# A change to a kernel

A Trainium2 kernel in Tile. Each change is traced through the code before it is run; then its result is given, and at the end why.

## The inputs

From the reference program:

~~~python
D_MODEL = 1024
BATCH = 1
SEQ = 512
DEPTH = 2
DA_HEADS = 4
DA_QK_DIM = 64
DA_V_DIM = 2 * DA_QK_DIM
DA_QK_WIDTH = DA_HEADS * 2 * DA_QK_DIM
DA_WIDTH = DA_HEADS * DA_V_DIM
ROPE_THETA = 500000.0
ROT_DIM = DA_QK_DIM // 4
Q_BLOCK = 128
HG_HEADS = 4
HG_K_DIM = 128
HG_V_DIM = 128
HG_K_WIDTH = HG_HEADS * HG_K_DIM
HG_V_WIDTH = HG_HEADS * HG_V_DIM
HG_CHUNK = 64
FFN_HIDDEN = -(-8 * D_MODEL // (3 * 256)) * 256
NORM_EPS = 1e-6
IN_SIZES = (DA_QK_WIDTH, DA_QK_WIDTH, DA_WIDTH,
            HG_K_WIDTH, HG_K_WIDTH, HG_K_WIDTH, HG_V_WIDTH, HG_V_WIDTH,
            D_MODEL, D_MODEL)
IN_WIDTH = sum(IN_SIZES)
kernel_name = "hybrid_diffattn_hgrn2_gated_encoder"
_drawn_inputs = setup_inputs
def setup_inputs(seed: int = 0) -> dict:
    key = jax.random.key(seed)
    ks = jax.random.split(key, 18)
    nrm = jax.random.normal
    f32 = jnp.float32
    x = nrm(ks[0], (BATCH, SEQ, D_MODEL), f32)
    offset = jax.random.randint(ks[1], (BATCH, 1), 0, 1024, dtype=jnp.int32)
    positions = offset + jnp.arange(SEQ, dtype=jnp.int32)[None, :]
    w_in = nrm(ks[2], (DEPTH, D_MODEL, IN_WIDTH), f32) * D_MODEL ** -0.5
    da_lambda = nrm(ks[3], (DEPTH, 4, DA_QK_DIM), f32) * 0.1
    da_norm = 1.0 + 0.02 * nrm(ks[4], (DEPTH, DA_WIDTH), f32)
    hg_lb_logits = 0.5 * nrm(ks[5], (2, DEPTH, HG_K_WIDTH), f32)
    hg_norm = 1.0 + 0.02 * nrm(ks[6], (DEPTH, HG_V_WIDTH), f32)
    w_a = nrm(ks[7], (DEPTH, DA_WIDTH, D_MODEL), f32) * DA_WIDTH ** -0.5
    w_b = nrm(ks[8], (DEPTH, HG_V_WIDTH, D_MODEL), f32) * HG_V_WIDTH ** -0.5
    w_o = nrm(ks[9], (DEPTH, D_MODEL, D_MODEL), f32) * D_MODEL ** -0.5
    attn_norm = 1.0 + 0.02 * nrm(ks[10], (DEPTH, D_MODEL), f32)
    ffn_norm = 1.0 + 0.02 * nrm(ks[11], (DEPTH, D_MODEL), f32)
    w_gate = nrm(ks[12], (DEPTH, D_MODEL, FFN_HIDDEN), f32) * D_MODEL ** -0.5
    w_up = nrm(ks[13], (DEPTH, D_MODEL, FFN_HIDDEN), f32) * D_MODEL ** -0.5
    w_down = nrm(ks[14], (DEPTH, FFN_HIDDEN, D_MODEL), f32) * FFN_HIDDEN ** -0.5
    final_norm = 1.0 + 0.02 * nrm(ks[15], (D_MODEL,), f32)
    return {"x": x, "positions": positions, "w_in": w_in, "da_lambda": da_lambda,
            "da_norm": da_norm, "hg_lb_logits": hg_lb_logits, "hg_norm": hg_norm,
            "w_a": w_a, "w_b": w_b, "w_o": w_o, "attn_norm": attn_norm,
            "ffn_norm": ffn_norm, "w_gate": w_gate, "w_up": w_up, "w_down": w_down,
            "final_norm": final_norm}
def setup_inputs(seed=0):
    import zlib
    import numpy as np
    out = dict(_drawn_inputs(seed))
    spreads = {}
    factors = {'da_norm': 4.741, 'hg_norm': 6.614, 'ffn_norm': 2.972, 'final_norm': 2.865}
    for name, (base, spread) in spreads.items():
        noise = np.random.default_rng([zlib.crc32(name.encode()), seed]).standard_normal(out[name].shape)
        drawn = base * np.exp(spread * noise) if base else spread * noise
        out[name] = __import__('jax').numpy.asarray(drawn.astype(out[name].dtype))
    for name, factor in factors.items():
        out[name] = (out[name] * factor).astype(out[name].dtype)
    return out
~~~

## The kernel

This version passes the check below.

~~~python
import math
from contextlib import ExitStack
import concourse.bass as bass
import concourse.tile as tile
from concourse import mybir
from concourse.masks import make_identity
from concourse._compat import with_exitstack
F32 = mybir.dt.float32
F32R = mybir.dt.float32r
I32 = mybir.dt.int32
I8 = mybir.dt.int8
AF = mybir.ActivationFunctionType
ALU = mybir.AluOpType
AX = mybir.AxisListType
PSUM = bass.MemoryType.PSUM
P = 128
D = 1024
DC = D // P
T = 512
TC = T // P
LAYERS = 2
HEADS = 4
FFN = 2816
FC = FFN // P
EPS = 1e-6
THETA = 500000.0
ROT = 16
FAC = 4
A_Q, A_K, A_V, B_Q, B_FF, B_FB, B_I, B_G, G_A, G_B = (
    0, 512, 1024, 1536, 2048, 2560, 3072, 3584, 4096, 5120)
V_ATT, V_FFN, V_DA, V_HG, V_LB = 0, 16, 32, 40, 48
def _bits(x, n):
    m, e = math.frexp(x)
    return math.ldexp(math.floor(m * (1 << n)), e - n)
@with_exitstack
def kernel_body(
    ctx: ExitStack,
    tc: tile.TileContext,
    x: bass.AP,
    small: bass.AP,
    positions: bass.AP,
    w_in: bass.AP,
    da_lambda: bass.AP,
    w_a: bass.AP,
    w_b: bass.AP,
    w_o: bass.AP,
    w_gate: bass.AP,
    w_up: bass.AP,
    w_down: bass.AP,
    final_norm: bass.AP,
    out: bass.AP,
):
    nc = tc.nc
    PE, DVE, ACT, POOL = nc.tensor, nc.vector, nc.scalar, nc.gpsimd
    load = nc.sync.dma_start
    urgent = tc.high_priority
    def act(o, i, func, bias=None, scale=None, accum=None):
        kw = {}
        if bias is not None:
            kw["bias"] = bias
        if scale is not None:
            kw["scale"] = scale
        if accum is not None:
            kw["accum_out"] = accum
        return ACT.activation(o, i, func, **kw)
    def tt(o, a, b, op):
        return DVE.tensor_tensor(o, a, b, op)
    def stt(o, a, s, b, op0, op1):
        return DVE.scalar_tensor_tensor(o, a, s, b, op0, op1)
    def tsc(o, a, s1, s2, op0, op1=None):
        if op1 is None:
            return DVE.tensor_scalar(o, a, s1, None, op0)
        return DVE.tensor_scalar(o, a, s1, s2, op0, op1)
    def split_act(src, hi, lo):
        return ACT.copy(hi, src), tt(lo, src, hi.bitcast(F32), ALU.subtract)
    def behind(ins, other):
        tc.add_manual_dep(ins.ins, other.ins.name,
                          mybir.DependencyInfo(mybir.DependencyClass.NoSync, mybir.DependencyReason.DATA),
                          reason="keep the tensor engine from waiting")
    cp = ctx.enter_context(tc.tile_pool(name="const", bufs=1))
    wp = ctx.enter_context(tc.tile_pool(name="wraw", bufs=2))
    hp = ctx.enter_context(tc.tile_pool(name="wsplit", bufs=3))
    pm = ctx.enter_context(tc.tile_pool(name="pmain", bufs=4, space=PSUM))
    pside = ctx.enter_context(tc.tile_pool(name="pside", bufs=4, space=PSUM))
    sm = ctx.enter_context(tc.tile_pool(name="small", bufs=2))
    def bank(name="s"):
        return pside.tile([P, T], F32, tag="s", name=name)
    def mbank(name="m"):
        return pm.tile([P, T], F32, tag="m", name=name)
    ident = cp.tile([P, P], F32, name="ident")
    make_identity(nc, ident)
    ones = cp.tile([P, P], F32, name="ones")
    DVE.memset(ones, 1.0)
    ones_r = cp.tile([P, P], F32R, name="ones_r")
    DVE.tensor_copy(ones_r, ones)
    eps = cp.tile([P, 1], F32, name="eps")
    DVE.memset(eps, EPS)
    one = cp.tile([P, 1], F32, name="one")
    DVE.memset(one, 1.0)
    seg = cp.tile([P, 8 * 65], F32, name="seg")
    DVE.memset(seg, 1.0)
    DVE.memset(seg.rearrange("p (b c) -> p b c", c=65)[:, :, 0:1], 0.0)
    masks = cp.tile([P, 5, P], I8, name="masks")
    vecs = cp.tile([P, 64], F32, name="vecs")
    cos = cp.tile([P, TC, 8], F32, name="cos")
    sin = cp.tile([P, TC, 8], F32, name="sin")
    dcoef = cp.tile([P, LAYERS, 2], F32, name="dcoef")
    lbt = cp.tile([P, 8], F32, name="lbt")
    ln1m = cp.tile([P, 8], F32, name="ln1m")
    dgain = cp.tile([P, 8], F32, name="dgain")
    xT = cp.tile([P, DC, T], F32, name="xT")
    hh = cp.tile([P, DC, T], F32R, tag="hh", name="hh")
    hl = cp.tile([P, DC, T], F32R, tag="hl", name="hl")
    rbc = cp.tile([P, T], F32, name="rbc")
    rcol = cp.tile([P, TC], F32, name="rcol")
    rcol8 = cp.tile([P, TC], F32, name="rcol8")
    sacc = cp.tile([P, T], F32, name="sacc")
    ready = {}
    def normed(src, c, gain):
        hi = act(hh[:, c, :], src, AF.Copy, scale=gain)
        return hi, stt(hl[:, c, :], src, gain, hh[:, c, :].bitcast(F32), ALU.mult, ALU.subtract)
    def squares(c, first):
        if first:
            act(sacc, xT[:, c, :], AF.Square)
        else:
            sq = sm.tile([P, T], F32, tag="sq", name="sq")
            act(sq, xT[:, c, :], AF.Square)
            tt(sacc, sacc, sq, ALU.add)
    def absorb(c, gain, first):
        normed(xT[:, c, :], c, gain)
        squares(c, first)
    def rsqrt_mean(o, ps, n):
        act(o, ps, AF.Ln, bias=eps, scale=1.0 / n)
        return act(o, o, AF.Exp, scale=-0.5)
    def row_scale(cols):
        sh = sm.tile([P, T], F32R, tag="sqh", name="sqh", bufs=1)
        sl = sm.tile([P, T], F32R, tag="sql", name="sql", bufs=1)
        _, mark = split_act(sacc, sh, sl)
        ps = bank("ssx")
        behind(PE.matmul(ps, ones_r, sh, start=True, stop=False), mark)
        PE.matmul(ps, ones_r, sl, start=False, stop=True)
        done = rsqrt_mean(rbc, ps, D)
        if cols:
            pt = bank("rt")
            for i in range(TC):
                PE.transpose(pt[:, i * P:(i + 1) * P], rbc[:, i * P:(i + 1) * P], ident)
            DVE.tensor_copy(rcol, pt.rearrange("p (i c) -> p i c", c=P)[:, :, 0])
            tsc(rcol8, rcol, 0.125, None, ALU.mult)
        return done
    def wload(src):
        _, k, c = src.shape
        raw = wp.tile([P, 2048], F32, tag="raw", name="raw")
        v = raw[:, :k * c].rearrange("p (k c) -> p k c", c=c)
        load(v, src)
        return v
    def wsplit(v):
        _, k, c = v.shape
        hi = hp.tile([P, 1024], F32R, tag="hi", name="hi")[:, :k * c].rearrange("p (k c) -> p k c", c=c)
        lo = hp.tile([P, 1024], F32R, tag="lo", name="lo")[:, :k * c].rearrange("p (k c) -> p k c", c=c)
        split_act(v, hi, lo)
        return hi, lo
    def rows(w, k0, nk, c0, n):
        return w[k0 * P:(k0 + nk) * P, c0:c0 + n].rearrange("(k p) c -> p k c", p=P)
    def mm3(ps, lh, ll, rh, rl, start, stop):
        PE.matmul(ps, lh, rh, start=start, stop=False)
        PE.matmul(ps, lh, rl, start=False, stop=False)
        PE.matmul(ps, ll, rh, start=False, stop=stop)
    def project_fm(w, cols, evac, k=DC, ah=None, al=None):
        ah = hh if ah is None else ah
        al = hl if al is None else al
        width = 2048 // k
        i = 0
        while i < len(cols):
            n = 1
            parts = ready.pop(cols[i], None)
            if parts is None:
                while n * P < width and i + n < len(cols) and cols[i + n] == cols[i] + n * P:
                    n += 1
                with urgent():
                    raw = wload(rows(w, 0, k, cols[i], n * P))
            for j in range(n):
                with urgent():
                    wh, wl = parts or wsplit(raw[:, :, j * P:(j + 1) * P])
                ps = mbank()
                for c in range(k):
                    mm3(ps, wh[:, c, :], wl[:, c, :], ah[:, c, :], al[:, c, :], c == 0, c == k - 1)
                with urgent():
                    evac(i + j, ps)
            i += n
    def project_tm(w, c0, evac):
        ps = [mbank() for _ in range(TC)]
        for g in range(2):
            with urgent():
                raw = wload(rows(w, 4 * g, 4, c0, 512))
            for s in range(2):
                with urgent():
                    wh, wl = wsplit(raw[:, 2 * s:2 * s + 2, :])
                for t in range(TC):
                    for j in range(2):
                        c = 4 * g + 2 * s + j
                        tok = slice(t * P, (t + 1) * P)
                        mm3(ps[t], hh[:, c, tok], hl[:, c, tok], wh[:, j, :], wl[:, j, :],
                            c == 0, c == DC - 1)
        for t in range(TC):
            with urgent():
                evac(t, ps[t])
    lnexp = ACT.preload_act_table_set("natural_log_exp_and_others")
    for j in range(5):
        b = 1 << j
        m = masks[:, j, :]
        POOL.memset(m, 1)
        POOL.affine_select(out=m, in_=m, pattern=[[-b, P // b], [0, b]], base=0, channel_multiplier=1,
                           compare_op=ALU.is_ge, fill=0)
        POOL.affine_select(out=m, in_=m, pattern=[[b, P // b], [0, b]], base=b - 1, channel_multiplier=-1,
                           compare_op=ALU.is_ge, fill=0)
    with tc.tile_pool(name="init", bufs=1, reuse_waits="tile") as ip:
        posi = ip.tile([P, TC], I32, name="posi")
        lam = ip.tile([P, 512], F32, name="lam")
        chunks = lambda c, n: load(xT[:, c:c + n, :], x[c * P:(c + n) * P, :].rearrange("(c p) t -> p c t", p=P))
        scale = lambda c, n: norms.extend(normed(xT[:, i, :], i, vecs[:, V_ATT + i:V_ATT + i + 1])
                                          for i in range(c, c + n))
        norms = []
        with urgent():
            ACT.dma_start(vecs, small)
            first = [wp.tile([P, 2048], F32, tag="raw", name="raw")[:, :DC * P].rearrange("p (k c) -> p k c", c=P)
                     for _ in range(2)]
            chunks(0, 1)
            load(first[0][:, 0:4, :], rows(w_in[0], 0, 4, B_FF + 0 * P, P))
            load(first[0][:, 4:8, :], rows(w_in[0], 4, 4, B_FF + 0 * P, P))
            chunks(1, 2)
            chunks(3, 2)
            load(first[1][:, 0:8, :], rows(w_in[0], 0, 8, B_FF + 1 * P, P))
            chunks(5, 3)
            load(posi, positions.rearrange("o (c p) -> p (o c)", p=P))
        load(lam, da_lambda.rearrange("l a b -> (l a b)").unsqueeze(0).to_broadcast([P, 512]))
        with urgent():
            for i in range(2):
                ready[B_FF + i * P] = [hp.tile([P, 1024], F32R, tag=tag, name=tag).rearrange("p (k c) -> p k c", c=P)
                                       for tag in ("hi", "lo")]
            def split(i, k0, n):
                hi, lo = ready[B_FF + i * P]
                k = slice(k0, k0 + n)
                norms.append(split_act(first[i][:, k, :], hi[:, k, :], lo[:, k, :]))
            split(0, 0, 4)
            scale(0, 1)
            scale(1, 1)
            split(0, 4, 4)
            scale(2, 2)
            split(1, 0, 4)
            scale(4, 2)
            split(1, 4, 4)
            scale(6, 2)
            for a, b in zip(norms, norms[1:]):
                for j in range(2):
                    behind(b[j], a[j])
        with tc.issue_after(norms[-1][1].ins):
            for c in range(DC):
                squares(c, c == 0)
        with tc.issue_after(norms[-1][1].ins):
            lv = lam.rearrange("p (g j e) -> p g j e", j=2, e=64)
            lp = ip.tile([P, 4, 64], F32, name="lp")
            tt(lp, lv[:, :, 0, :], lv[:, :, 1, :], ALU.mult)
            ls = ip.tile([P, 4], F32, name="ls")
            DVE.tensor_reduce(ls, lp, AX.X, ALU.add)
            act(ls, ls, AF.Exp)
            for l in range(LAYERS):
                lam_init = 0.8 - 0.6 * math.exp(-0.3 * l)
                DVE.memset(dcoef[:, l, 0:1], 1.0)
                tt(dcoef[:, l, 1:2], ls[:, 2 * l + 1:2 * l + 2], ls[:, 2 * l:2 * l + 1], ALU.subtract)
                tsc(dcoef[:, l, 1:2], dcoef[:, l, 1:2], -lam_init, None, ALU.add)
                tsc(dgain[:, 4 * l:4 * l + 4], vecs[:, V_DA + 4 * l:V_DA + 4 * l + 4],
                    1.0 - lam_init, None, ALU.mult)
            lg = vecs[:, V_LB:V_LB + 16].rearrange("p (d l h) -> p d l h", d=2, l=2)
            sme = ip.tile([P, 2, 2, 4], F32, name="sme")
            smx = ip.tile([P, 2, 4], F32, name="smx")
            tt(smx, lg[:, :, 0, :], lg[:, :, 1, :], ALU.max)
            for l in range(2):
                tt(sme[:, :, l, :], lg[:, :, l, :], smx, ALU.subtract)
            sme_f = sme.rearrange("p d l h -> p (d l h)")
            act(sme_f, sme_f, AF.Exp)
            tt(smx, sme[:, :, 0, :], sme[:, :, 1, :], ALU.add)
            smx_f = smx.rearrange("p d h -> p (d h)")
            DVE.reciprocal(smx_f, smx_f)
            for l in range(2):
                tt(sme[:, :, l, :], sme[:, :, l, :], smx, ALU.mult)
            lbv = lbt.rearrange("p (d h) -> p d h", d=2)
            tt(lbv, sme[:, :, 0, :], sme[:, :, 1, :], ALU.add)
            tt(lbv, lbv, sme[:, :, 0, :], ALU.subtract)
            act(ln1m, lbt, AF.Ln, bias=one, scale=-1.0)
            scaled_in = row_scale(True)
            sins = []
            invf = ip.tile([P, 8], F32, name="invf")
            for i in range(8):
                DVE.memset(invf[:, i:i + 1], THETA ** (-2.0 * i / ROT))
            posf = ip.tile([P, TC], F32, name="posf")
            DVE.tensor_copy(posf, posi)
            ang = ip.tile([P, TC, 8], F32, name="ang")
            tt(ang, posf.unsqueeze(2).to_broadcast([P, TC, 8]),
               invf.unsqueeze(1).to_broadcast([P, TC, 8]), ALU.mult)
            ang = ang.rearrange("p a b -> p (a b)")
            magic = 1.5 * 2.0 ** 23
            tau = 2.0 * math.pi
            c1 = _bits(tau, 8)
            c2 = _bits(tau - c1, 8)
            c3 = _bits(tau - c1 - c2, 8)
            c4 = tau - c1 - c2 - c3
            lim = 3.1415925
            for dst, quarter in ((sin, 0.0), (cos, 0.25)):
                n = ip.tile([P, 32], F32, tag="n", name="n")
                nh = ip.tile([P, 32], F32, tag="nh", name="nh")
                r = ip.tile([P, 32], F32, tag="r", name="r")
                tsc(n, ang, 1.0 / tau, quarter, ALU.mult, ALU.add)
                tsc(n, n, magic, None, ALU.add)
                tsc(n, n, -magic, None, ALU.add)
                tsc(nh, n, 1.0 / 256, magic, ALU.mult, ALU.add)
                tsc(nh, nh, -magic, 256.0, ALU.add, ALU.mult)
                tt(n, n, nh, ALU.subtract)
                stt(r, nh, -c1, ang, ALU.mult, ALU.add)
                for part, c in ((n, c1), (nh, c2), (n, c2), (nh, c3), (n, c3), (nh, c4), (n, c4)):
                    stt(r, part, -c, r, ALU.mult, ALU.add)
                if quarter:
                    tsc(r, r, 0.5 * math.pi, None, ALU.add)
                tsc(r, r, lim, -lim, ALU.min, ALU.max)
                with tc.issue_after(scaled_in.ins):
                    sins.append(act(dst.rearrange("p a b -> p (a b)"), r, AF.Sin))
            with tc.issue_after(sins[-1].ins):
                lnexp = ACT.preload_act_table_set("natural_log_exp_and_others")
    def sigmoid(v):
        act(v, v, AF.Exp, scale=-1.0)
        act(v, v, AF.Ln, bias=one)
        return act(v, v, AF.Exp, scale=-1.0)
    def head_squares(ps):
        sq = sm.tile([P, T], F32, tag="sq", name="hsq")
        act(sq, ps, AF.Square)
        sh = sm.tile([P, T], F32R, tag="sqh", name="sqh", bufs=1)
        sl = sm.tile([P, T], F32R, tag="sql", name="sql", bufs=1)
        first = ACT.copy(sh, sq)
        tt(sl, sq, sh.bitcast(F32), ALU.subtract)
        return (ps, sq, sh, sl), first
    def head_norm(ps, sq, sh, sl, gain, mark):
        ss = bank("hss")
        mm = PE.matmul(ss, ones_r, sh, start=True, stop=False)
        if mark is not None:
            behind(mm, mark)
        PE.matmul(ss, ones_r, sl, start=False, stop=True)
        rsqrt_mean(sq, ss, P)
        stt(sq, ps, gain, sq, ALU.mult, ALU.mult)
        return sq
    def hgrn_head(l, h, q, z, sg, vB, oh, ol, hgp):
        flat = lambda v: v.rearrange("p d c -> p (d c)")
        blocks = lambda v: v.rearrange("p (b c) -> p b c", c=64)
        lk = hgp.tile([P, 2, T], F32, tag="lk", name="lk")
        cum = hgp.tile([P, 2, 8, 65], F32, tag="cum", name="cum")
        DVE.memset(cum[:, :, :, 0:1], 0.0)
        g16 = cum.rearrange("p d b c -> p (d b) c")[:, :, 1:65]
        lk16, z16 = blocks(flat(lk)), blocks(flat(z))
        act(lk, z, AF.Abs)
        act(lk, lk, AF.Exp, scale=-1.0)
        act(lk, lk, AF.Ln, bias=one)
        if l == 0:
            stt(g16, z16, 0.0, lk16, ALU.min, ALU.subtract)
            tt(lk16, g16, z16, ALU.subtract)
        else:
            stt(flat(lk), flat(z), 0.0, flat(lk), ALU.min, ALU.subtract)
            for d in range(2):
                col = slice(4 * d + h, 4 * d + h + 1)
                tsc(lk[:, d, :], lk[:, d, :], ln1m[:, col], None, ALU.add)
            act(g16, lk16, AF.Exp)
            for d in range(2):
                col = slice(4 * d + h, 4 * d + h + 1)
                act(cum[:, d, :, 1:65], cum[:, d, :, 1:65], AF.Ln, bias=lbt[:, col])
            tt(g16, g16, lk16, ALU.max)
            tt(lk, lk, z, ALU.subtract)
        kk = z
        act(kk, lk, AF.Exp)
        k0, k1 = kk[:, 0, :], kk[:, 1, :]
        tt(k0, k0, k1, ALU.add)
        ev = lambda v, i: v.rearrange("p b (c two) -> p b c two", two=2)[:, :, :, i]
        tt(ev(blocks(k1), 1), ev(blocks(lk[:, 0, :]), 0), ev(cum[:, 0, :, 1:65], 1), ALU.add)
        tt(ev(blocks(k1), 0), ev(blocks(lk[:, 1, :]), 1), ev(cum[:, 1, :, 1:65], 0), ALU.add)
        act(k1, k1, AF.Exp)
        tt(kk, kk, q.unsqueeze(1).to_broadcast([P, 2, T]), ALU.mult)
        for d in range(2):
            row = cum[:, d].rearrange("p b c -> p (b c)")
            DVE.tensor_tensor_scan(row, seg, row, 0.0, ALU.mult, ALU.add)
        cf, cb, xb = cum[:, 0, :, 1:65], cum[:, 1, :, 1:65], cum[:, 1, :, 0:64]
        af, ab = blocks(lk[:, 0, :]), blocks(lk[:, 1, :])
        tt(af, af, cf, ALU.subtract)
        tt(ab, ab, xb, ALU.add)
        tot = cum[:, :, :, 64]
        pre = sm.tile([P, 2, 4, 2], F32, tag="pre", name="pre")
        suf = sm.tile([P, 2, 4, 2], F32, tag="suf", name="suf")
        dec = sm.tile([P, 2, 4], F32, tag="dec", name="dec")
        t2 = tot.rearrange("p d (b two) -> p d b two", two=2)
        DVE.memset(pre[:, :, :, 0], 0.0)
        DVE.tensor_copy(pre[:, :, :, 1], t2[:, :, :, 0])
        DVE.tensor_copy(suf[:, :, :, 1], t2[:, :, :, 1])
        tt(suf[:, :, :, 0], t2[:, :, :, 0], t2[:, :, :, 1], ALU.add)
        act(dec, suf[:, :, :, 0], AF.Exp)
        def chunk_states(d):
            f = hgp.tile([P, 2, T], F32, tag="fac", name="fs", bufs=FAC)
            early, late = slice(0, 6), slice(2, 8)
            span = lambda v, r: v[:, d].rearrange("p b two -> p (b two)")[:, r].unsqueeze(2).to_broadcast([P, 6, 64])
            Q, K = blocks(f[:, 0, :]), blocks(f[:, 1, :])
            if d == 0:
                qr, kr = late, early
                tt(Q[:, qr], cf[:, qr], span(pre, qr), ALU.add)
                tt(K[:, kr], af[:, kr], span(suf, kr), ALU.add)
            else:
                qr, kr = early, late
                tt(Q[:, qr], span(suf, qr), xb[:, qr], ALU.subtract)
                tt(K[:, kr], ab[:, kr], span(pre, kr), ALU.add)
            act(Q[:, qr], Q[:, qr], AF.Exp)
            act(K[:, kr], K[:, kr], AF.Exp)
            qc, kc = slice(qr.start * 64, qr.stop * 64), kr.start // 2
            tt(f[:, 0, qc], f[:, 0, qc], q[:, qc], ALU.mult)
            return f, kc
        def turned(f, kc):
            pt = bank("kt")
            for i in range(3):
                c = (kc + i) * P
                PE.transpose(pt[:, i * P:(i + 1) * P], f[:, 1, c:c + P], ident)
            kt = hgp.tile([P, 3, P], F32, tag="kt", name="kt")
            return kt, ACT.copy(kt.rearrange("p i c -> p (i c)"), pt[:, :3 * P])
        def states(d, kt, kc, *marks):
            ps = bank("st")
            for i in range(3):
                mm = PE.matmul(ps[:, i * P:(i + 1) * P], kt[:, i, :], vB[:, kc + i, h * P:(h + 1) * P],
                               start=True, stop=True)
                for mark in marks:
                    behind(mm, mark)
            S = hgp.tile([P, 3, P], F32, tag=f"S{d}", name="S")
            order = (0, 1, 2) if d == 0 else (2, 1, 0)
            for n, i in enumerate(order):
                if n == 0:
                    DVE.tensor_copy(S[:, i, :], ps[:, i * P:(i + 1) * P])
                else:
                    stt(S[:, i, :], S[:, order[n - 1], :], dec[:, d, kc + i:kc + i + 1],
                        ps[:, i * P:(i + 1) * P], ALU.mult, ALU.add)
            return S
        def level(L):
            f = hgp.tile([P, 2, T], F32, tag="fac", name="fl", bufs=FAC)
            Q, K = blocks(f[:, 0, :]), blocks(f[:, 1, :])
            if L == 64:
                side = lambda v, i: v.rearrange("p (b two) c -> p b two c", two=2)[:, :, i]
                of, ob = [tot[:, d].rearrange("p (b two) -> p b two", two=2)[:, :, 0:1].to_broadcast([P, 4, 64])
                          for d in range(2)]
                act(side(Q, 1), side(cf, 1), AF.Exp)
                act(side(K, 1), side(ab, 1), AF.Exp)
                tt(side(Q, 0), ob, side(xb, 0), ALU.subtract)
                tt(side(K, 0), side(af, 0), of, ALU.add)
                act(side(Q, 0), side(Q, 0), AF.Exp)
                mark = act(side(K, 0), side(K, 0), AF.Exp)
            else:
                side = lambda v, i: v.rearrange("p b (n two c) -> p b n two c", two=2, c=L)[:, :, :, i]
                mid = lambda v: side(v, 0)[:, :, :, L - 1:L].to_broadcast([P, 8, 32 // L, L])
                of, ob = mid(cf), mid(cb)
                tt(side(Q, 1), side(cf, 1), of, ALU.subtract)
                tt(side(K, 1), side(ab, 1), ob, ALU.subtract)
                tt(side(Q, 0), ob, side(xb, 0), ALU.subtract)
                tt(side(K, 0), side(af, 0), of, ALU.add)
                mark = act(f, f, AF.Exp)
            tt(f[:, 0, :], f[:, 0, :], q, ALU.mult)
            return f[:, 1, :], f[:, 0, :], mark
        A = hgp.tile([P, TC, P], F32, tag="A", name="A")
        def scores(K, Q, mark):
            ps = bank("sc")
            for s in range(TC):
                c = slice(s * P, (s + 1) * P)
                mm = PE.matmul(ps[:, c], K[:, c], Q[:, c], start=True, stop=True)
                behind(mm, mark)
            return ps.rearrange("p (i c) -> p i c", c=P), mm
        def place(L, pv):
            if L == 64:
                ACT.copy(A, pv)
            elif L >= 16:
                for i in range(64 // L):
                    c = slice(i * 2 * L, (i + 1) * 2 * L)
                    ACT.copy(A[c, :, c], pv[c, :, c])
            else:
                j = (2 * L).bit_length() - 1 if L else 0
                DVE.copy_predicated(A, masks[:, j, :].unsqueeze(1).to_broadcast([P, TC, P]), pv)
        ff, fk = chunk_states(0)
        fb, bk = chunk_states(1)
        kf, _ = turned(ff, fk)
        kb, turn = turned(fb, bk)
        done = None
        for L in (64, 32, 16, 8, 4, 2):
            *kq, mark = level(L)
            if L == 32:
                S = [states(0, kf, fk, turn, mark), states(1, kb, bk, turn, mark)]
            if done is not None:
                place(done[0], scores(*done[1], mark)[0])
            done = (L, kq)
        kh = hgp.tile([P, 2, T], F32R, tag="fac", name="kh", bufs=FAC)
        kl = hgp.tile([P, 2, T], F32R, tag="fac", name="kl", bufs=FAC)
        mark = ACT.copy(kh, kk)
        tt(kl, kk, kh.bitcast(F32), ALU.subtract)
        pv, mark = scores(*done[1], mark)
        place(2, pv)
        for i in (1, 0):
            ps = bank("nr")
            behind(PE.matmul(ps, ones_r, kh[:, i, :], start=True, stop=False), mark)
            PE.matmul(ps, ones_r, kl[:, i, :], start=False, stop=True)
            place(i, ps.rearrange("p (i c) -> p i c", c=P))
        po = bank("po")
        last = None
        for c in range(TC):
            tok = slice(c * P, (c + 1) * P)
            terms = [(vB[:, c, h * P:(h + 1) * P], A[:, c, :])]
            if c < TC - 1:
                terms.insert(0, (S[1][:, c, :], fb[:, 0, tok]))
            if c > 0:
                terms.insert(0, (S[0][:, c - 1, :], ff[:, 0, tok]))
            for i, (a, b) in enumerate(terms):
                mm = PE.matmul(po[:, tok], a, b, start=i == 0, stop=i == len(terms) - 1)
                if last is not None:
                    behind(mm, last)
                last = mm
        g = V_HG + 4 * l + h
        parts, first = head_squares(po)
        with tc.issue_after(first.ins):
            mark = sigmoid(sg)
        o = head_norm(*parts, vecs[:, g:g + 1], mark)
        tt(o, o, sg, ALU.mult)
        split_act(o, oh, ol)
    def rope(v, tp):
        w = v.rearrange("p t (g e) -> p t g e", e=64)
        x1, x2 = w[:, :, :, 0:8], w[:, :, :, 8:16]
        cb = cos.unsqueeze(2).to_broadcast([P, TC, 8, 8])
        sb = sin.unsqueeze(2).to_broadcast([P, TC, 8, 8])
        tmp = tp.tile([P, 2, T], F32, tag="e", name="rp", bufs=2).rearrange("p a (b t g e) -> p (a b) t g e", b=2, t=TC, e=8)
        a, b, c, d = [tmp[:, i] for i in range(4)]
        tt(a, x1, cb, ALU.mult)
        tt(b, x2, sb, ALU.mult)
        tt(c, x2, cb, ALU.mult)
        tt(d, x1, sb, ALU.mult)
        tt(x1, a, b, ALU.subtract)
        tt(x2, c, d, ALU.add)
    def attention(l, aq, ak, avh, avl, oh, ol, ap):
        def operands(h):
            half = [slice(0, 64), slice(64, 128)]
            turned = []
            for src in (aq, ak):
                pt = bank("qkt")
                for t in range(TC):
                    PE.transpose(pt[:, t * P:(t + 1) * P], src[:, t, h * P:(h + 1) * P], ident)
                turned.append(pt)
            q2 = ap.tile([P, 2, T], F32R, tag="q2", name="q2", bufs=1)
            ka = ap.tile([P, 2, T], F32R, tag="ka", name="ka", bufs=1)
            kb = ap.tile([P, 2, T], F32R, tag="kb", name="kb", bufs=1)
            for pt, dst, swapped in ((turned[0], q2, None), (turned[1], ka, kb)):
                for c in range(2):
                    own, other = half[c], half[1 - c]
                    hi = dst[own, c, :]
                    ACT.copy(hi, pt[own, :])
                    mark = tt(dst[other, c, :], pt[own, :], hi.bitcast(F32), ALU.subtract)
                    if swapped is not None:
                        ACT.copy(swapped[other, c, :], pt[own, :])
                        mark = tt(swapped[own, c, :], pt[own, :], hi.bitcast(F32), ALU.subtract)
            return (q2, ka, kb), mark
        def exps(q2, ka, kb, t, mark):
            tok = slice(t * P, (t + 1) * P)
            nm = sm.tile([P, 2], F32, tag="nm", name="nm")
            den = sm.tile([P, 2], F32, tag="den", name="den")
            e = ap.tile([P, 2, T], F32, tag="e", name="e", bufs=2)
            ps = [bank("qk") for c in range(2)]
            for c in range(2):
                mm = PE.matmul(ps[c], q2[:, c, tok], ka[:, c, :], start=True, stop=False)
                if t == 0 and c == 0:
                    behind(mm, mark)
                PE.matmul(ps[c], q2[:, c, tok], kb[:, c, :], start=False, stop=True)
            for c in range(2):
                DVE.tensor_reduce(nm[:, c:c + 1], ps[c], AX.X, ALU.max, negate=True)
                mark = act(e[:, c, :], ps[c], AF.Exp, bias=nm[:, c:c + 1], accum=den[:, c:c + 1])
            return e, den, mark
        def weights(e, den):
            DVE.reciprocal(den, den)
            tt(den, den, dcoef[:, l, :], ALU.mult)
            tsc(e[:, 1, :], e[:, 1, :], den[:, 1:2], None, ALU.mult)
            return stt(e[:, 0, :], e[:, 0, :], den[:, 0:1], e[:, 1, :], ALU.mult, ALU.add)
        def values(h, wh, wl, mark):
            po = bank("ao")
            hc = slice(h * P, (h + 1) * P)
            for s in range(TC):
                if s == 0 and mark is not None:
                    behind(PE.matmul(po, avh[:, s, hc], wh[:, s, :], start=True, stop=False), mark)
                    PE.matmul(po, avh[:, s, hc], wl[:, s, :], start=False, stop=False)
                    PE.matmul(po, avl[:, s, hc], wh[:, s, :], start=False, stop=False)
                else:
                    mm3(po, avh[:, s, hc], avl[:, s, hc], wh[:, s, :], wl[:, s, :], s == 0, s == TC - 1)
            return head_squares(po)[0]
        def finish(h, parts, mark):
            o = head_norm(*parts, dgain[:, 4 * l + h:4 * l + h + 1], mark)
            split_act(o, oh[:, h, :], ol[:, h, :])
        todo = [(h, t) for h in range(HEADS) for t in range(TC)]
        ops, mark = operands(0)
        e, den, _ = exps(*ops, 0, mark)
        for n, (h, t) in enumerate(todo):
            mark = weights(e, den)
            if t == 0:
                if h:
                    parts = values(h - 1, wh, wl, mark)
                wh = ap.tile([P, TC, T], F32R, tag="wh", name="wh", bufs=1)
                wl = ap.tile([P, TC, T], F32R, tag="wl", name="wl", bufs=1)
            elif t == 1 and h:
                finish(h - 1, parts, mark)
            w, mark = e, None
            if n + 1 < len(todo):
                if t == TC - 1:
                    ops, mark = operands(h + 1)
                e, den, mark = exps(*ops, todo[n + 1][1], mark)
            pt = bank("wt")
            for s in range(TC):
                tr = PE.transpose(pt[:, s * P:(s + 1) * P], w[:, 0, s * P:(s + 1) * P], ident)
                if mark is not None:
                    behind(tr, mark)
            tok = slice(t * P, (t + 1) * P)
            split_act(pt.rearrange("p (s c) -> p s c", c=P), wh[:, :, tok], wl[:, :, tok])
        finish(HEADS - 1, values(HEADS - 1, wh, wl, None), None)
    last_silu = None
    for l in range(LAYERS):
        win = w_in[l]
        an = [vecs[:, V_FFN + 8 * l + c:V_FFN + 8 * l + c + 1] for c in range(DC)]
        with ExitStack() as mix:
            gp = mix.enter_context(tc.tile_pool(name=f"mix{l}", bufs=1, reuse_waits="tile"))
            obh = gp.tile([P, HEADS, T], F32R, tag="obh", name="obh")
            obl = gp.tile([P, HEADS, T], F32R, tag="obl", name="obl")
            aq = gp.tile([P, TC, 512], F32, name="aq")
            ak = gp.tile([P, TC, 512], F32, name="ak")
            gb = gp.tile([P, DC, T], F32, name="gb")
            def to_tm(dst, sc):
                return lambda t, ps: act(dst[:, t, :], ps, AF.Copy, scale=sc[:, t:t + 1])
            def scaled(dst):
                return lambda i, ps: tt(dst(i), ps, rbc, ALU.mult)
            def gate_b(i0, n):
                project_fm(win, [G_B + (i0 + i) * P for i in range(n)], scaled(lambda i: gb[:, i0 + i, :]))
                for i in range(i0, i0 + n, 1):
                    sigmoid(gb[:, i:min(i + 1, i0 + n), :])
            with tc.tile_pool(name=f"hgrn{l}", bufs=2, reuse_waits="tile") as hgp:
                vB = hgp.tile([P, TC, 512], F32, name="vB", bufs=1)
                heads = {}
                def gates_in(h0):
                    for h in (h0, h0 + 1):
                        heads[h] = (hgp.tile([P, T], F32, tag="q", name="q"),
                                    hgp.tile([P, 2, T], F32, tag="z", name="z"),
                                    hgp.tile([P, T], F32, tag="sg", name="sg"))
                    for d, c0 in ((0, B_FF), (1, B_FB)):
                        project_fm(win, [c0 + h0 * P, c0 + (h0 + 1) * P],
                                   scaled(lambda i: heads[h0 + i][1][:, d, :]))
                    project_fm(win, [B_Q + h0 * P, B_Q + (h0 + 1) * P], scaled(lambda i: heads[h0 + i][0]))
                def gates_out(h0):
                    project_fm(win, [B_G + h0 * P, B_G + (h0 + 1) * P], scaled(lambda i: heads[h0 + i][2]))
                def run(h):
                    hgrn_head(l, h, *heads[h], vB, obh[:, h, :], obl[:, h, :], hgp)
                gates_in(0)
                project_tm(win, B_I, to_tm(vB, rcol))
                gates_out(0)
                with tc.issue_after(lnexp.ins):
                    run(0)
                run(1)
                project_tm(win, A_Q, to_tm(aq, rcol8))
                gates_in(2)
                gates_out(2)
                run(2)
                run(3)
                project_tm(win, A_K, to_tm(ak, rcol))
                gate_b(0, 4)
            with tc.tile_pool(name=f"merge{l}", bufs=1, reuse_waits="tile") as gm, ExitStack() as late:
                oah = gm.tile([P, HEADS, T], F32R, name="oah")
                oal = gm.tile([P, HEADS, T], F32R, name="oal")
                avh = gm.tile([P, TC, 512], F32R, name="avh")
                avl = gm.tile([P, TC, 512], F32R, name="avl")
                def values(t, ps):
                    act(avh[:, t, :], ps, AF.Copy, scale=rcol[:, t:t + 1])
                    stt(avl[:, t, :], ps, rcol[:, t:t + 1], avh[:, t, :].bitcast(F32), ALU.mult, ALU.subtract)
                project_tm(win, A_V, values)
                with tc.tile_pool(name=f"attn{l}", bufs=1, reuse_waits="tile") as ap:
                    rope(aq, ap)
                    rope(ak, ap)
                    attention(l, aq, ak, avh, avl, oah, oal, ap)
                    gate_b(4, 4)
                    project_fm(w_b[l], [i * P for i in range(DC)],
                               lambda i, ps: tt(gb[:, i, :], gb[:, i, :], ps, ALU.mult),
                               k=4, ah=obh, al=obl)
                    ga = [gp.tile([P, HEADS, T], F32, tag=tag, name="ga") for tag in ("obh", "obl")]
                    for j in range(2):
                        project_fm(win, [G_A + (4 * j + i) * P for i in range(4)], scaled(lambda i: ga[j][:, i, :]))
                        for i in range(0, 4, 1):
                            sigmoid(ga[j][:, i:i + 1, :])
                mp = late.enter_context(tc.tile_pool(name=f"mrg{l}", bufs=1, reuse_waits="tile"))
                mh = mp.tile([P, DC, T], F32R, name="mh")
                ml = mp.tile([P, DC, T], F32R, name="ml")
                def merge(i, ps):
                    g = ga[i // 4][:, i % 4, :]
                    tt(g, g, ps, ALU.mult)
                    tt(gb[:, i, :], gb[:, i, :], g, ALU.add)
                    split_act(gb[:, i, :], mh[:, i, :], ml[:, i, :])
                project_fm(w_a[l], [i * P for i in range(DC)], merge, k=4, ah=oah, al=oal)
                def residual(i, ps):
                    tt(xT[:, i, :], xT[:, i, :], ps, ALU.add)
                    absorb(i, an[i], i == 0)
                project_fm(w_o[l], [i * P for i in range(DC)], residual, ah=mh, al=ml)
                row_scale(False)
        with tc.tile_pool(name=f"ffn{l}", bufs=2, reuse_waits="tile") as fp:
            gh = fp.tile([P, FC, T], F32R, name="gh", bufs=1)
            gl = fp.tile([P, FC, T], F32R, name="gl", bufs=1)
            for f0 in range(0, FC, 2):
                with urgent():
                    rg = wload(rows(w_gate[l], 0, DC, f0 * P, 256))
                    ru = wload(rows(w_up[l], 0, DC, f0 * P, 256))
                for f in (f0, f0 + 1):
                    c0 = slice((f - f0) * P, (f - f0 + 1) * P)
                    tmp = []
                    for raw in (rg, ru):
                        with urgent():
                            wh, wl = wsplit(raw[:, :, c0])
                        ps = mbank()
                        for c in range(DC):
                            mm3(ps, wh[:, c, :], wl[:, c, :], hh[:, c, :], hl[:, c, :], c == 0, c == DC - 1)
                        s = fp.tile([P, T], F32, tag=f"gu{len(tmp)}", name="gu")
                        with urgent():
                            tt(s, ps, rbc, ALU.mult)
                            if not tmp:
                                last_silu = act(s, s, AF.Silu)
                        tmp.append(s)
                    with urgent():
                        tt(tmp[0], tmp[0], tmp[1], ALU.mult)
                        split_act(tmp[0], gh[:, f, :], gl[:, f, :])
            with tc.issue_after(last_silu.ins):
                lnexp = ACT.preload_act_table_set("natural_log_exp_and_others")
            groups = [(0, 8), (8, 8), (16, 6)]
            if l < LAYERS - 1:
                nn = [vecs[:, V_ATT + 8 * (l + 1) + c:V_ATT + 8 * (l + 1) + c + 1] for c in range(DC)]
                for c0 in range(0, DC, 2):
                    ps = [mbank(), mbank()]
                    for k0, nk in groups:
                        with urgent():
                            raw = wload(rows(w_down[l], k0, nk, c0 * P, 256))
                        for j in range(2):
                            with urgent():
                                wh, wl = wsplit(raw[:, :, j * P:(j + 1) * P])
                            for k in range(nk):
                                f = k0 + k
                                mm3(ps[j], wh[:, k, :], wl[:, k, :], gh[:, f, :], gl[:, f, :],
                                    f == 0, f == FC - 1)
                    for j in range(2):
                        with urgent():
                            tt(xT[:, c0 + j, :], xT[:, c0 + j, :], ps[j], ALU.add)
                            absorb(c0 + j, nn[c0 + j], c0 + j == 0)
                with tc.issue_after(lnexp.ins):
                    row_scale(True)
            else:
                xt = cp.tile([P, TC, D], F32, tag="hh", name="xt")
                fng = cp.tile([P, D], F32, tag="hl", name="fng")
                load(fng, final_norm.unsqueeze(0).to_broadcast([P, D]))
                for t in range(TC):
                    for half in range(2):
                        pt = bank("xt")
                        for c in range(4):
                            PE.transpose(pt[:, c * P:(c + 1) * P],
                                         xT[:, 4 * half + c, t * P:(t + 1) * P], ident)
                        ACT.copy(xt[:, t, half * 512:(half + 1) * 512], pt)
                ps = [[mbank(), mbank()] if t < 2 else [bank(), bank()] for t in range(TC)]
                order = [(k, t, half) for k in range(FC - 3) for t in range(TC) for half in range(2)]
                order += [(k, t, half) for t in range(TC) for half in range(2) for k in range(FC - 3, FC)]
                sp = {}
                for k, t, half in order:
                    if k not in sp:
                        with urgent():
                            if k % 2 == 0:
                                raw = wload(rows(w_down[l], k, 2, 0, D))
                            sp[k] = wsplit(raw[:, k % 2:k % 2 + 1, :])
                    wh, wl = sp[k]
                    tok, cs = slice(t * P, (t + 1) * P), slice(half * 512, (half + 1) * 512)
                    mm3(ps[t][half], gh[:, k, tok], gl[:, k, tok], wh[:, 0, cs], wl[:, 0, cs],
                        k == 0, k == FC - 1)
                for t in range(TC):
                    ss = sm.tile([P, 2], F32, tag="fss", name="fss")
                    v = [xt[:, t, half * 512:(half + 1) * 512] for half in range(2)]
                    for half in range(2):
                        tt(v[half], v[half], ps[t][half], ALU.add)
                        sq = sm.tile([P, T], F32, tag="sq", name="sqf")
                        act(sq, v[half], AF.Square, accum=ss[:, half:half + 1])
                    tt(ss[:, 0:1], ss[:, 0:1], ss[:, 1:2], ALU.add)
                    for half in range(2):
                        tt(v[half], v[half], fng[:, half * 512:(half + 1) * 512], ALU.mult)
                    with tc.issue_after(lnexp.ins):
                        rsqrt_mean(ss[:, 0:1], ss[:, 0:1], D)
                    act(v[0], v[0], AF.Copy, scale=ss[:, 0:1])
                    tsc(v[1], v[1], ss[:, 0:1], None, ALU.mult)
                    for half in range(2):
                        load(out[0, t * P:(t + 1) * P, half * 512:(half + 1) * 512], v[half])
_INS = ['x', 'small', 'positions', 'w_in', 'da_lambda', 'w_a', 'w_b', 'w_o', 'w_gate', 'w_up', 'w_down', 'final_norm']
_OUTS = [((1, 512, 1024), 'float32')]
def _layout(inputs):
    import numpy as _np
    vectors = [_np.asarray(inputs[name]).reshape(-1, P) for name in (
        "attn_norm", "ffn_norm", "da_norm", "hg_norm", "hg_lb_logits")]
    return dict(inputs, x=_np.asarray(inputs["x"])[0].T, small=_np.concatenate(vectors).T)
def kernel(**inputs):
    import numpy as _np
    import concourse.bacc as _bacc
    import concourse.tile as _tile
    from concourse import mybir as _mybir
    from concourse.bass_utils import run_bass_kernel_spmd as _run
    nc = _bacc.Bacc("TRN2", target_bir_lowering=False, num_devices=1, dynamic_dma_scratch_size=1024)
    inputs = _layout(inputs)
    arrays, args = {}, []
    for name in _INS:
        a = _np.ascontiguousarray(inputs[name])
        arrays[f"in_{name}_dram"] = a
        args.append(nc.dram_tensor(f"in_{name}_dram", a.shape, _mybir.dt.from_np(a.dtype), kind="ExternalInput").ap())
    for i, (shape, dtype) in enumerate(_OUTS):
        dt = _mybir.dt.from_np(_np.dtype(dtype))
        args.append(nc.dram_tensor(f"out_{i}_dram", shape, dt, kind="ExternalOutput").ap())
    with _tile.TileContext(nc) as tc:
        kernel_body(tc, *args)
    r = _run(nc, [arrays], core_ids=[0])
    got = tuple(r.results[0][f"out_{i}_dram"] for i in range(len(_OUTS)))
    return got[0]
~~~

## The check

Each version is built for the chip and then run in the instruction-level simulator with its race detector on. The run must end, and the outputs must be finite and agree with the reference within bounds. A version can fail by a data race, a semaphore race, a deadlock, NaN or inf, wrong values, a read of memory that it has not written, or a refusal by the build. The simulator fills memory that was never written with NaN and refuses most reads of bytes that still belong to an earlier tile. Tile gives a tile its slot at its first write; tiles of one tag take their slots in the order in which the code first writes them, while other ready work may be reordered; a deadlock over slots is found when the kernel is built.

## Change 1, to the kernel above

~~~diff
--- before.py
+++ after.py
@@ -661,8 +661,9 @@
                 run(1)
                 project_tm(win, A_Q, to_tm(aq, rcol8))
                 gates_in(2)
+                pass
+                run(2)
                 gates_out(2)
-                run(2)
                 run(3)
                 project_tm(win, A_K, to_tm(ak, rcol))
                 gate_b(0, 4)
~~~

### Trace

1. The diff has one hunk, in the layer loop's `hgrn{l}` block. `pass` is added and does nothing. `run(2)` moves from after `gates_out(2)` to before it, and `run(3)` stays after. Touched: `heads[2]`, `heads[3]`, tag `sg` (bufs 2, `[P, T]` F32, 2 KiB per slot), `obh[:, 2, :]` and `obl[:, 2, :]`, the scratch tags of `hgrn_head`, and the `pmain` banks of the `B_G` projection. No shape or size changes.

2. Who writes head 2's operands? `gates_in(2)` makes `heads[2]` and `heads[3]` from three `hgp.tile` calls each, with tags `q`, `z` and `sg`. It then projects `B_FF` and `B_FB` into `heads[h0 + i][1]` and `B_Q` into `heads[h0 + i][0]`, with i = 0, 1. So q and z of heads 2 and 3 are written before the moved call. Index 2, `sg`, has no writer in `gates_in`. Its `hgp.tile` call writes nothing.

3. The writer of `sg` is `gates_out(2)`: `project_fm(win, [B_G + h0 * P, B_G + (h0 + 1) * P], scaled(lambda i: heads[h0 + i][2]))`. Its evacuation is `tt(dst(i), ps, rbc, ALU.mult)`. For i = 0 it writes `heads[2][2]`, for i = 1 `heads[3][2]`. In the changed text both are traced after all of `run(2)`.

4. First trips: `gates_in(0)`, `project_tm(B_I)`, `gates_out(0)`, `run(0)`, `run(1)`. Heads 0 and 1 have `sg` written by `gates_out(0)` before either run. These are unchanged and fill the two `sg` slots. `run(3)` still follows `gates_out(2)`, so head 3 has its writer first. Only head 2 is exposed, in both layers.

5. Does `run(2)` use `sg` before its end, and is that use a read? Near the end of `hgrn_head` stands `mark = sigmoid(sg)`. Its first instruction is `act(v, v, AF.Exp, scale=-1.0)`, with input and output on the same tile. It is therefore both the first write, which takes the slot, and a read of every one of the 512 columns on 128 partitions. No earlier instruction put a value there under this handle. `tt(o, o, sg, ALU.mult)` reads the result afterwards.

6. Could the scheduler place the `B_G` evacuation ahead of that activation, since it sits under `urgent()`? Dependencies come from the traced access history. The evacuation of `heads[2][2]` is traced after the sigmoid's accesses and the `tt(o, o, sg, ...)`, so it is a write after read and write after write that must follow them. Priority reorders only ready work, so the value arrives too late on every schedule.

7. What do the bytes hold? In tag `sg` the third tile first written is head 2's, now by the activation. The two slots last belonged to heads 0 and 1, whose final readers are the `tt(o, o, sg, ...)` in `run(0)` and `run(1)`. Head 2's tile takes a released slot and reads bytes that still belong to the earlier tile. The simulator refuses such a read. Were the bytes instead treated as fresh they would be NaN, but the refused or unwritten read comes at that first Exp either way.

8. Does a slot cycle stop the build before that? Sg tile 3 (head 2) waits for head 0's release and tile 4 (head 3) for head 1's. Both come from runs already traced, and neither waits on `gates_out(2)`. In `gates_out(2)` the evacuation of head 2 waits for `run(2)` to finish while holding one `pmain` bank of four. `run(2)` uses `pside` banks and its own `fac`, `lk`, `cum`, `kt` and `A` slots, and none of its operands comes from that projection. The weight tiles `raw`, `hi` and `lo` are freed by splits and matmuls, which do not need the evacuation. No cycle follows.

9. Other places: `vB` was written earlier, `obh[:, 2, :]` is still written once in `run(2)` and read later, and `po` lives inside the head. Every access stays legal for its engine: the ACT Exp on SBUF F32 is the same instruction as before. No footprint grows. Tile still derives the semaphores, so no manual increment or wait moves.

10. Weighing: the read of `heads[2][2]` by the first Exp in `sigmoid`, before any write of its values, is certain in layer 0. The wrong gate values that would follow come later. The forecast is a refused read of memory holding an earlier tile's data.

Verdict before the run: it reads memory that it has not written, or goes out of bounds (chance of passing: 2 in 100).

### Result

The version read memory that it had not written, or went out of bounds.

~~~text
RuntimeError: Attempt to read data for sbuf tensor sg_1171 (id: 152) accessed memory that's potentially conflicting with
  - sg_297 (line 647, id: 65)
~~~

## Trying a fix

Steps 5 and 7 found this fault. The tile read, `sg_1171` (id 152), is head 2's `sg` at the first Exp of `sigmoid`; `sg_297` (id 65, line 647) is the slot's earlier tile, likely head 0's. Head 2's gate projection must precede `run(2)`; head 3's may stay behind.

~~~diff
--- before.py
+++ after.py
@@ -650,6 +650,6 @@
                                    scaled(lambda i: heads[h0 + i][1][:, d, :]))
                     project_fm(win, [B_Q + h0 * P, B_Q + (h0 + 1) * P], scaled(lambda i: heads[h0 + i][0]))
-                def gates_out(h0):
-                    project_fm(win, [B_G + h0 * P, B_G + (h0 + 1) * P], scaled(lambda i: heads[h0 + i][2]))
+                def gates_out(h0, n=2):
+                    project_fm(win, [B_G + (h0 + i) * P for i in range(n)], scaled(lambda i: heads[h0 + i][2]))
                 def run(h):
                     hgrn_head(l, h, *heads[h], vB, obh[:, h, :], obl[:, h, :], hgp)
@@ -663,6 +663,7 @@
                 gates_in(2)
                 pass
+                gates_out(2, 1)
                 run(2)
-                gates_out(2)
+                gates_out(3, 1)
                 run(3)
                 project_tm(win, A_K, to_tm(ak, rcol))
~~~

`gates_out(2, 1)` writes all of `heads[2][2]` before `run(2)` reads it, and `gates_out(3, 1)` writes `heads[3][2]` before `run(3)`. `gates_out(0)` keeps its two columns. Each single projection loads 128 columns, 1024 of the 2048 floats in `raw`, and uses one bank. No tile grows, and the two `sg` slots come from heads 0 and 1, already traced. The remaining risk is a slot or queue cycle from the new order, which seems small. Chance of passing: 94 in 100.

The patched version passed the check.

The pass bears out that head 2's gate lacked a writer ahead of `sigmoid(sg)`; the patched version was not run on a chip. The try's claim that the projection must precede `run(2)` is too strict: its write has only to be traced before `sigmoid(sg)` inside that call. The patch cures the fault. It gives up the later place of head 2's projection, keeping only head 3's behind `run(2)`, and splits one 256-column weight load into two of 128. Issuing head 2's projection inside `hgrn_head`, just before `sigmoid(sg)`, would be another place, which no run tested.

## Why change 1 failed

A tile must have its values from a writer traced before its first reader: Tile derives dependencies from the traced accesses, and a `tile()` call supplies none. The rule about earlier bytes comes from the check's description and the message; the missing writer comes from the code. Before the change, `gates_out(2)` stood ahead of `run(2)` and protected the read.

On a chip the result would be wrong: the code would gate head 2 with the sigmoid of a stale tile, and the later `B_G` result for head 2 would feed nothing. That is not run.

The trace in hindsight. The cause was reached as well as the outcome. Steps 3 and 5 decided it, and both hold. The first result bears out step 8's finding that no slot cycle stops the build, since the program was built and ran up to a refused read. It also settles step 7's alternative between fresh NaN and an earlier tile's bytes. Step 8's pairing of head 2's tile with head 0's slot remains likely, as the message gives the tiles' names and ids and line 647, the `sg` tile call that all heads share, but not the head. Step 8 overstates one wait: head 2's evacuation must follow `tt(o, o, sg, ALU.mult)`, as step 6 says, and not all of `run(2)`, whose closing `split_act(o, oh, ol)` does not touch `sg`. The patched version passed with a writer for head 2 alone moved ahead of `run(2)`, which agrees with step 4 that only head 2 was exposed.

To carry over. When a call that consumes tiles is moved ahead of a producer call, check each element of the tuple it receives for its own writer ahead of its first read, since a `tile()` call beside filled tiles writes nothing. An in-place first operation on such a tile is a read of whatever its slot holds, an earlier tile's bytes or memory never written.
